# A change to a kernel

A Trainium2 kernel in raw Bass. Each change is traced through the code before it is run; then its result is given, and at the end why.

## The inputs

From the reference program:

~~~python
D_MODEL = 1024
BATCH = 1
SEQ = 256
DEPTH = 1
CHUNK = 64
D_RNN = 1280
H_RNN = 16
RNN_BLOCK = D_RNN // H_RNN
CONV_A = 4
LRU_C = 8.0
H_ATT = 16
HEAD_DIM = 64
D_ATT = H_ATT * HEAD_DIM
Q_BLOCK = 128
D_FF = 3 * D_MODEL
CONV_F = 3
N_BRANCH = 2
D_IN = 2 * D_RNN + 3 * D_ATT + H_ATT + N_BRANCH * D_MODEL
RMS_EPS = 1e-6
DEPTH_2 = 2
N_MIXERS = 2
N_A_LAYERS = (DEPTH_2 + 1) // 2
N_B_LAYERS = DEPTH_2 // 2
HGRN_EXPAND = 128
HGRN_HEADS = D_MODEL // HGRN_EXPAND
HGRN_FDIM = HGRN_HEADS * HGRN_EXPAND
HGRN_IDIM = D_MODEL // HGRN_HEADS
HGRN_CHUNK = 64
ATTN_HEADS = 8
ATTN_HEAD_DIM = D_MODEL // ATTN_HEADS
MOBA_BLOCK = 256
MOBA_TOPK = 3
MOBA_QCHUNK = 32
REL_BUCKETS = 32
REL_MAX_DISTANCE = 1024
D_FF_2 = -(-(8 * D_MODEL) // (3 * 256)) * 256
_drawn_inputs = setup_inputs
def setup_inputs(seed=0):
    out = dict(first_inputs(seed))
    for name, value in second_inputs(seed + 1).items():
        if name != "x":
            out[name + "_2"] = value
    return out
def setup_inputs(seed=0):
    import zlib
    import numpy as np
    out = dict(_drawn_inputs(seed))
    spreads = {}
    factors = {'b_rg_a': 8.0,
     'b_rg_x': 8.0,
     'b_merge': 8.0,
     'conv_f_b': 5.976,
     'norm_mix_2': 6.742,
     'norm_ffn_2': 4.567,
     'hgrn_lb_logits_2': 8.0,
     'hgrn_out_norm_2': 8.0,
     'final_norm_2': 2.832}
    for name, (base, spread) in spreads.items():
        noise = np.random.default_rng([zlib.crc32(name.encode()), seed]).standard_normal(out[name].shape)
        drawn = base * np.exp(spread * noise) if base else spread * noise
        out[name] = __import__('jax').numpy.asarray(drawn.astype(out[name].dtype))
    for name, factor in factors.items():
        out[name] = (out[name] * factor).astype(out[name].dtype)
    return out
~~~

## The kernel

This version passes the check below. Parts that the changes do not touch are left out, as marked.

~~~python
from contextlib import ExitStack
import concourse.bass as bass
from concourse import mybir
F32 = mybir.dt.float32
F32R = mybir.dt.float32r
I32 = mybir.dt.int32
ACT = mybir.ActivationFunctionType
ALU = mybir.AluOpType
AX = mybir.AxisListType
P = 128
S = 256
D = 1024
C = D // P
D_RNN = 1280
R = D_RNN // P
RNN_BLOCK = 80
H_FOX, DH_FOX = 16, 64
H_MOBA, DH_MOBA = 8, 128
BUCKETS = 32
F1 = 3 * D // P
F2 = 2816 // P
EPS = 1e-6
LRU_C = 8.0
NEG = -1.0e30
BLK = 8
RING = 4
BANKS = 4
HI_AHEAD, LO_AHEAD = 4, 3
PHASES = [("xa", R, R), ("v", C, C), ("gates", 8, 0), ("ga", R, R), ("qk", 2 * C, 2 * C), ("sa", C, C), ("sb", C, C),
# ... lines 30 to 33 left out
PART, TILE = {}, {}
# ... lines 35 to 38 left out
PARTS, TILES = _p, _t
GATE_IN = [[0, 1], [0, 1, 2], [1, 2, 3], [2, 3, 4], [3, 4]]
GATE_PARTS = [[0, 1, 2], [3, 4]]
COLS, NCOL = {}, 0
# ... lines 43 to 48 left out
EXT = 3 * P
LEVELS = 8
UNITS = 82
def build(nc, stream, par_d, x_d, wf_d, table_d, onehot_d, ident_d, mask_d, lmask_d, out_d):
    scr = nc.dram_tensor("bias_rows", [H_MOBA, P, EXT], F32, kind="Internal")
    with ExitStack() as ctx:
        def sb(name, shape, dt=F32):
            return ctx.enter_context(nc.sbuf_tensor(name, shape, dt))
        def sem(name):
            return ctx.enter_context(nc.semaphore(name))
# ... lines 59 to 63 left out
        u_hi = sb("u_hi", [P, F1, S], F32R)
        u_lo = sb("u_lo", [P, F1, S], F32R)
        F = sb("work", [P, UNITS, S])
        par = sb("par", [P, NCOL])
        der = sb("derived", [P, 66])
        ident = sb("ident", [P, P])
# ... lines 70 to 75 left out
        ncum = sb("ncum", [H_FOX, S])
        cum_t = sb("cum_t", [P, 2, H_FOX])
        bank = [ctx.enter_context(nc.psum_tensor(f"bank{i}", [P, 512], F32)) for i in range(8)]
        def flat(ap):
            return ap.rearrange("p u t -> p (u t)")
        X = F[:, 52:60, :]
        RSTD = F[:, 81, :]
        SQT, ACC, SQL = F[:, 24, :], F[:, 25, :], F[:, 26, :]
        M = F[:, 12:20, :]
        SQ, HT = F[:, 60:68, :], F[:, 32:40, :]
        ext = flat(F[0:H_MOBA, 60:62, :])[:, 0:EXT]
        onehot = flat(F[0:BUCKETS, 44:46, :])[:, 0:EXT]
        table = F[0:BUCKETS, 46, 0:H_MOBA]
        XA, GA, XC = F[:, 0:10, :], F[:, 0:10, :], F[:, 10:20, :]
        Q, K, V = F[:, 20:28, :], F[:, 28:36, :], F[:, 36:44, :]
        WF_HI, WF_LO = (u[:, 2 * R + 2, 0:C * H_FOX] for u in (u_hi, u_lo))
        CUM_HI, CUM_LO = u_hi[0:H_FOX, 2 * R, :], u_lo[0:H_FOX, 2 * R, :]
        EYE_R = u_hi[0:H_FOX, 2 * R + 1, 0:H_FOX]
        SGA, SGB = F[:, 44:52, :], F[:, 52:60, :]
        RG, IG, ASQ = F[:, 60:70, :], F[:, 70:80, :], F[:, 48:50, :]
        PRA, PRB = F[:, 70:78, :], F[:, 0:8, :]
        UB, YB, GB, PB, GR = F[:, 0:4, :], F[:, 4:8, :], F[:, 8:10, :], F[:, 10:12, :], F[:, 0:2, :]
        FG, CUM, KK, QS = F[:, 0:8, :], F[:, 8:16, :], F[:, 16:24, :], F[:, 24:32, :]
        INP, OG = F[:, 32:40, :], F[:, 40:48, :]
        LM = flat(F[:, 48:52, :]).bitcast(I32).rearrange("p (l t) -> p l t", l=LEVELS)
        EB = [F[:, 0:8, :], F[:, 60:68, :]]
        PD = F[:, 68:76, :].rearrange("p u (z t) -> p (u z) t", z=2)
        PX = F[:, 76:80, :].rearrange("p u (z t) -> p (u z) t", z=2)
        ONES_ROW = F[:, 80, :]
        OC, OH = F[:, 8:16, :], F[:, 16:24, :]
        MQ, MK, MV = F[:, 0:8, :], F[:, 8:16, :], F[:, 32:40, :]
        BIAS = flat(F[:, 68:80, :]).rearrange("p (h e) -> p h e", h=H_MOBA)
        def col(name, c=0):
            return par[:, COLS[name] + c:COLS[name] + c + 1]
        def dcol(name, e):
            return par[:, bass.ds(e + COLS[name], 1)]
        D_SP, D_NSP, D_LB, D_1LB, D_T, D_E, D_EPS = 0, 10, 20, 28, 36, 46, 63
        touch = der[:, 62:63]
        RCOL = der[:, 64:66]
        landed = [sem(f"part_landed{i}") for i in range(RING)]
        hi_ready, lo_ready = sem("hi_ready"), sem("lo_ready")
        part_done, evacuated = sem("part_done"), sem("evacuated")
        x_in = [sem(f"x_half_in{i}") for i in range(2)]
        par_in, wf_in, tab_in, cst_in, x_back, lm_in, bias_in = (
            sem(n) for n in ("par_in", "wf_in", "table_in", "const_in", "x_back", "lmask_in", "bias_in"))
        ext_out, out_done = sem("bias_rows_out"), sem("out_done")
        ones_ready = sem("ones_ready")
        sq_ready, stat_done, rms_ready, rstd_ready = (
            sem(n) for n in ("square_ready", "stat_done", "rms_ready", "rstd_ready"))
        ht_ready, hh_ready, hl_ready, x_ready = sem("h_ready"), sem("h_hi_ready"), sem("h_lo_ready"), sem("x_ready")
        post_t, post_pool = sem("post_scaled"), sem("post_scaled_by_pool")
        ext_mm, ext_ready = sem("bias_rows_made"), sem("bias_rows_ready")
        act_step, dve_step, pool_step = sem("act_step"), sem("dve_step"), sem("pool_step")
        der_ready, sp_ln, lb_exp = sem("derived_ready"), sem("softplus_ln"), sem("lb_exp")
        f_mm, f_ln, cum_ready, cumt_mm, cumt_ready, cum_split = (
            sem(n) for n in ("f_mm", "f_ln", "cum_ready", "cum_t_mm", "cum_t_ready", "cum_split"))
        tap_done, taps_done, xch_ready, xcl_ready = (
            sem(n) for n in ("tap_done", "taps_done", "xc_hi_ready", "xc_lo_ready"))
        gates_evac, ix_done, tanh_done, decay_done, gain_done, root_done, scan_done, ya_done, yah, yal = (
            sem(n) for n in ("gates_evac", "ix_done", "tanh_done", "decay_done", "gain_done", "root_done",
                             "scan_done", "ya_done", "ya_hi_ready", "ya_lo_ready"))
        s_mm, s_evac, mx_done, negmax, exp_done, rsum_done, p_ready, pt_mm, pt_copied, pv_mm, y_hi, y_lo = (
            sem(n) for n in ("scores_mm", "scores_evac", "max_done", "negmax_ready", "exp_done", "rsum_ready",
                             "probs_ready", "probs_t_mm", "probs_t_copied", "pv_mm", "y_hi_ready", "y_lo_ready"))
        merged, mh, ml = sem("merged"), sem("merged_hi"), sem("merged_lo")
        pair_free, gate_ready, uh_ready, ul_ready = (
            sem(n) for n in ("pair_free", "gate_ready", "u_hi_ready", "u_lo_ready"))
        f_ready, k_ready, logf_ready, hcum_ready = sem("f_ready"), sem("k_ready"), sem("logf_ready"), sem("hcum_ready")
# ... lines 144 to 159 left out
        def lin(i, m, c):
            return c if isinstance(i, int) else i * m + c
        class Chain:
            def __init__(self, eng, s):
                self.eng, self.s, self.n = eng, s, 0
            def wait(self, ins):
                ins.then_inc(self.s, 1)
                self.n += 1
                self.eng.wait_ge(self.s, self.n)
        NORMS = {n: i for i, n in enumerate(["mix", "post", "ffn", "post2", "n0", "o", "f0", "n1", "f1", "final"])}
        X_SRC = {"ffn": (x_ready, 0), "n0": (x_ready, C), "f0": (x_ready, 2 * C), "n1": (evacuated, TILE["down1"]),
                 "f1": (evacuated, TILE["mo"]), "final": (evacuated, TILE["down2"])}
        PAIR_SUMS = ["mix", "ffn", "n0"]
        POOL_SUMS = ["post", "post2", "o", "f0", "n1", "f1", "final"]
        LAST_BY_ACT = ["post", "post2", "final"]
        NEXT = {"mix": "mix_pre", "ffn": "ffn_pre", "n0": "norm_mix", "f0": "norm_ffn", "n1": "norm_mix",
                "f1": "norm_ffn"}
        GAIN0 = {"mix": 0, "ffn": 0, "n0": 0, "f0": 0, "n1": C, "f1": C}
        SCANS = {}
        for t in range(R):
            SCANS.setdefault(H_FOX + 5 + (2 * t + 1) // 3, []).append(t)
        H_COUNT = {n: 8 * i for i, n in enumerate(["mix", "ffn", "n0", "f0", "n1", "f1"])}
# ... lines 182 to 190 left out
            def load(i, c):
                sp.wait_ge(lo_ready, lin(i, RING, c) - RING + 1)
                src = (stream[bass.ds(lin(i, RING, c), 1), :, :].rearrange("o p f -> p (o f)")
                       if not isinstance(i, int) else stream[c])
                sp.dma_start(raw[:, c % RING, :], src).then_inc(landed[c % RING], 16)
# ... lines 196 to 201 left out
        def _(act):
            A = nc.scalar.activation
            def hi(i, m, c):
                if isinstance(i, int) and c >= PARTS:
                    return
                slot = c % RING
                act.wait_ge(landed[slot], lin(i, 16 * m // RING, 16 * (c // RING + 1)))
                A(w_hi[:, slot, :], raw[:, slot, :], ACT.Copy).then_inc(hi_ready, 1)
            def multiplied(c, i=0, m=0):
                act.wait_ge(part_done, lin(i, m, c + 1))
            def out_of(t):
                return bank[t % BANKS][:, 0:S]
            def rms(norm, columns=False):
                act.wait_ge(stat_done, NORMS[norm] + 1)
                A(RSTD, bank[4][:, 0:S], ACT.Sqrt, scale=1.0 / D, bias=der[:, D_EPS:D_EPS + 1]).then_inc(rms_ready, 1)
                if columns:
                    A(RCOL, bank[4][:, S:S + 2], ACT.Sqrt, scale=1.0 / D,
                      bias=der[:, D_EPS:D_EPS + 1]).then_inc(col_rms, 1)
            def split(norm, c):
                if norm == "mix":
                    act.wait_ge(x_in[2 * c // C], 16)
                else:
                    act.wait_ge(X_SRC[norm][0], X_SRC[norm][1] + c + 1)
                A(h_hi[:, c, :], X[:, c, :], ACT.Copy, scale=col(NEXT[norm], GAIN0[norm] + c)).then_inc(hh_ready, 1)
                if norm in ("ffn", "n0"):
                    A(SQ[:, c, :], X[:, c, :], ACT.Square).then_inc(sq_ready, 1)
# ... lines 228 to 272 left out
            def logarithms():
                act.wait_ge(act_step, 5)
                A(az, az, ACT.Ln, bias=1.0).then_inc(f_ln, 1)
                A(der[:, D_SP:D_SP + R], e_lam, ACT.Ln, bias=1.0).then_inc(sp_ln, 1)
            lam, e_lam = par[:, COLS["lam"]:COLS["lam"] + R], der[:, D_T:D_T + R]
            z, az = att_s[0:H_FOX, 0, 0:S], att_s[0:H_FOX, 1, 0:S]
            def token_pair(name, n, dst, scale):
                multiplied(PART[name] + n + 1)
                for tok in range(2):
                    src = out_of(TILE[name] + n + tok)
                    A(dst[:, 4 * tok + n // 2, :], src, ACT.Copy, scale=scale[:, tok:tok + 1]).then_inc(evacuated, 1)
                for j in range(2):
                    hi(0, 0, PART[name] + n + j + HI_AHEAD)
# ... lines 286 to 303 left out
            def lru_decay(t):
                act.wait_ge(ix_done, t + 1)
                act.wait_ge(gates_evac, R + t + 1)
                A(XC[:, t, :], RG[:, t, :], ACT.Tanh, scale=der[:, D_SP + t:D_SP + t + 1]).then_inc(tanh_done, 1)
                act.wait_ge(tanh_done, t + 1)
                A(RG[:, t, :], RG[:, t, :], ACT.Exp, scale=der[:, D_NSP + t:D_NSP + t + 1]).then_inc(decay_done, 1)
# ... lines 310 to 314 left out
            def lru_gelu():
                act.wait_ge(ga_normed, R)
                A(GA, GA, ACT.Gelu_apprx_tanh).then_inc(gelu_done, 1)
            def lru_root():
                act.wait_ge(gain_done, R)
                A(XC, XC, ACT.Sqrt).then_inc(root_done, 1)
            def lru_out(t):
                act.wait_ge(ya_done, t + 1)
                A(u_hi[:, R + t, :], GA[:, t, :], ACT.Copy).then_inc(yah, 1)
            def exps(n):
                b = n % 2
                act.wait_ge(negmax, n + 1)
                for j, (a, e) in enumerate([(0, P), (P, EXT)]):
                    A(att_s[:, b, a:e], att_s[:, b, a:e], ACT.Exp, bias=stat_s[:, b, 2 + j:3 + j],
                      accum_out=stat_s[:, b, 4 + j:5 + j]).then_inc(exp_done, 1)
            def copy_pt(n):
                act.wait_ge(pt_mm, n + 1)
                if n >= 2:
                    act.wait_ge(pv_mm, n - 1)
                A(att_pt[:, n % 2, :], bank[6][:, 0:EXT], ACT.Copy).then_inc(pt_copied, 1)
            def head_out(n, t):
                act.wait_ge(pv_mm, n + 1)
                A(u_hi[:, t, :], bank[7][:, 0:S], ACT.Copy).then_inc(y_hi, 1)
            def merge_gate(n):
                act.wait_ge(evacuated, TILE["sa"] + n + 1)
                dst = (SGA if n < C else SGB)[:, n % C, :]
                A(dst, dst, ACT.Sigmoid, bias=col("b_merge", n)).then_inc(sg_ready, 1)
# ... lines 342 to 455 left out
            def feed(name, per, norm):
                for j in range(per * C):
                    multiplied(PART[name] + j)
                    if j < per * C - 1:
                        hi(0, 0, PART[name] + j + HI_AHEAD)
                    if j % per == per - 1:
                        split(norm, j // per)
                hi(0, 0, PART[name] + per * C - 1 + HI_AHEAD)
            def swiglu(name):
                with act.Fori(0, 2 * F2 // 4) as i:
                    A(touch, touch, ACT.Silu)
                    for j in range(4):
                        multiplied(PART[name] + j, i, 4)
                        if j % 2:
                            act.wait_ge(evacuated, lin(i, 4, TILE[name] + j))
                            A(GB[:, j // 2, :], GR[:, j // 2, :], ACT.Silu).then_inc(gate_ready, 1)
                        hi(i, 4, PART[name] + j + HI_AHEAD)
# ... lines 473 to 528 left out
        def _(dve):
            v = nc.vector
            chain = Chain(dve, dve_step)
            def lo(i, m, c):
                if isinstance(i, int) and c >= PARTS:
                    return
                slot = c % RING
                dve.wait_ge(hi_ready, lin(i, m, c + 1))
                v.tensor_tensor(w_lo[:, slot, :], raw[:, slot, :], w_hi[:, slot, :].bitcast(F32),
                                ALU.subtract).then_inc(lo_ready, 1)
            def multiplied(c, i=0, m=0):
                dve.wait_ge(part_done, lin(i, m, c + 1))
            def out_of(t):
                return bank[t % BANKS][:, 0:S]
            def step(name, j):
                lo(0, 0, PART[name] + j + LO_AHEAD)
            def columns(n):
                dve.wait_ge(col_mm, n)
                v.tensor_copy(RCOL, bank[4][:, S:S + 2]).then_inc(col_ready, 1)
            def rstd(norm, with_columns=False):
                dve.wait_ge(rms_ready, NORMS[norm] + 1)
                v.reciprocal(RSTD, RSTD).then_inc(rstd_ready, 1)
                if with_columns:
                    dve.wait_ge(col_rms, 1)
                    v.reciprocal(RCOL, RCOL).then_inc(col_ready, 1)
                dve.wait_ge(rstd_ready, NORMS[norm] + 1)
            def h_low(norm, c):
                dve.wait_ge(hh_ready, H_COUNT[norm] + c + 1)
                v.scalar_tensor_tensor(out=h_lo[:, c, :], in0=X[:, c, :], scalar=col(NEXT[norm], GAIN0[norm] + c),
                                       in1=h_hi[:, c, :].bitcast(F32), op0=ALU.mult,
                                       op1=ALU.subtract).then_inc(hl_ready, 1)
            def normed(dst, t):
                v.tensor_tensor(dst, out_of(t), RSTD, ALU.mult).then_inc(evacuated, 1)
            def add_normed(norm, gain, n0, after):
                rstd(norm)
                def scaled(c):
                    if c % 2 == 0:
                        dve.wait_ge(evacuated, TILE["wo" if norm == "post" else "down"] + c + 1)
                        v.tensor_tensor(M[:, c, :], M[:, c, :], RSTD, ALU.mult).then_inc(post_t, 1)
                scaled(0)
                for c in range(C):
# ... lines 570 to 589 left out
            for r, l in enumerate((l0, l1)):
                v.tensor_tensor(der[:, D_E + C * r:D_E + C * r + C], l, der[:, D_LB:D_LB + C],
                                ALU.subtract).then_inc(der_ready, 1)
            dve.wait_ge(wf_in, 16)
            v.tensor_copy(WF_HI, wf[:, :]).then_inc(wf_split, 1)
            dve.wait_ge(wf_split, 1)
            v.tensor_tensor(WF_LO, wf[:, :], WF_HI.bitcast(F32), ALU.subtract).then_inc(wf_split, 1)
            lo(0, 0, 2)
            step("xa", 0)
            rstd("mix")
            for p in range(R // 2):
# ... lines 601 to 609 left out
                for j in (1, 2, 3):
                    for t in pair:
# ... lines 612 to 615 left out
                        ins = v.scalar_tensor_tensor(out=XC[:, t, j:S], in0=XA[:, t, 0:S - j],
                                                     scalar=col("conv_w", (3 - j) * R + t), in1=XC[:, t, j:S],
                                                     op0=ALU.mult, op1=ALU.add)
                        ins.then_inc(taps_done if j == 3 else tap_step, 1)
            def parameters():
                lam = par[:, COLS["lam"]:COLS["lam"] + R]
# ... lines 622 to 630 left out
                chain.wait(v.tensor_tensor(e1, e0, e1, ALU.add))
                chain.wait(v.reciprocal(e1, e1))
                chain.wait(v.tensor_tensor(der[:, D_LB:D_LB + C], e0, e1, ALU.mult))
                v.tensor_scalar(der[:, D_1LB:D_1LB + C], der[:, D_LB:D_LB + C], -1.0, 1.0, ALU.mult,
                                ALU.add).then_inc(der_ready, 1)
            def forget_sums():
                dve.wait_ge(f_ln, 1)
                z, az = att_s[0:H_FOX, 0, 0:S], att_s[0:H_FOX, 1, 0:S]
                chain.wait(v.tensor_scalar(z, z, 0.0, None, ALU.min))
                chain.wait(v.tensor_tensor(az, az, z, ALU.subtract))
                chain.wait(v.memset(z, 1.0))
                v.tensor_tensor_scan(ncum[:, :], z, az, 0.0, ALU.mult, ALU.add).then_inc(cum_ready, 1)
            for n in range(C):
                step("v", n)
                if n == 0:
                    dve.wait_ge(f_mm, 1)
                    v.tensor_tensor(att_s[0:H_FOX, 0, 0:S], bank[7][0:H_FOX, 0:S], RSTD[0:H_FOX, :],
                                    ALU.mult).then_inc(f_normed, 1)
            for n in range(8):
                step("gates", n)
                if n == 0:
                    forget_sums()
                if n == 4:
                    parameters()
            def lru_gain(t):
                dve.wait_ge(square_done, t + 1)
                v.scalar_tensor_tensor(out=XC[:, t, :], in0=ASQ[:, t % 2, :], scalar=1.0, in1=XC[:, t, :],
                                       op0=ALU.add, op1=ALU.mult).then_inc(gain_done, 1)
            def lru_scan(t):
                dve.wait_ge(b_done, t + 1)
                v.tensor_tensor_scan(XC[:, t, :], RG[:, t, :], IG[:, t, :], 0.0, ALU.mult,
                                     ALU.add).then_inc(scan_done, 1)
            def lru_lo(t):
                dve.wait_ge(yah, t + 1)
                v.tensor_tensor(u_lo[:, R + t, :], GA[:, t, :], u_hi[:, R + t, :].bitcast(F32),
                                ALU.subtract).then_inc(yal, 1)
            def maxima(n):
                b = n % 2
                dve.wait_ge(s_evac, 2 * n + 2)
                for j, (a, e) in enumerate([(0, P), (P, EXT)]):
                    v.tensor_reduce(stat_s[:, b, j:j + 1], att_s[:, b, a:e], AX.X, ALU.max).then_inc(mx_done, 1)
                dve.wait_ge(mx_done, 2 * n + 2)
                v.tensor_scalar(stat_s[:, b, 2:4], stat_s[:, b, 0:2], -1.0, None, ALU.mult).then_inc(negmax, 1)
            def probabilities(n):
                b = n % 2
                dve.wait_ge(exp_done, 2 * n + 2)
                v.reciprocal(stat_s[:, b, 6:8], stat_s[:, b, 4:6]).then_inc(rsum_done, 1)
                dve.wait_ge(rsum_done, n + 1)
                for j, (a, e) in enumerate([(0, P), (P, EXT)]):
                    v.tensor_scalar(att_s[:, b, a:e], att_s[:, b, a:e], stat_s[:, b, 6 + j:7 + j], None,
                                    ALU.mult).then_inc(p_ready, 1)
            def head_low(t, count):
                dve.wait_ge(y_hi, count)
                v.tensor_tensor(u_lo[:, t, :], bank[7][:, 0:S], u_hi[:, t, :].bitcast(F32),
                                ALU.subtract).then_inc(y_lo, 1)
            def fox_shift(n):
                b = n % 2
                dve.wait_ge(s_mm, n + 1)
                if n >= 2:
                    dve.wait_ge(pt_mm, n - 1)
                for j, (a, e) in enumerate([(0, P), (P, EXT)]):
                    v.scalar_tensor_tensor(out=att_s[:, b, a:e], in0=bank[4 + b][:, a:e], scalar=cum_t[:, j, n:n + 1],
                                           in1=mask[:, a:e], op0=ALU.add, op1=ALU.add).then_inc(s_evac, 1)
            dve.wait_ge(cst_in, 32)
            for t in range(R):
                step("ga", t)
                if t >= 1:
                    lru_gain(t - 1)
                if t == 4:
                    dve.wait_ge(cumt_mm, 1)
                    v.tensor_scalar(cum_t[:, :, :], bank[7][:, 0:2 * H_FOX].rearrange("p (b h) -> p b h", b=2), -1.0,
                                    None, ALU.mult).then_inc(cumt_ready, 1)
            dve.wait_ge(cumt_ready, 1)
            dve.wait_ge(evacuated, TILE["qk"])
            for s in range(4 * C):
                step("qk", s)
# ... lines 707 to 709 left out
                    head_low((s - 6) // 2, (s - 6) // 2 + 1)
                for t in SCANS.get(s, []):
                    lru_scan(t)
                for t in SCANS.get(s - 3, []):
                    lru_lo(t)
                multiplied(PART["qk"] + s)
                t = s // 2 % C
                if s >= 2 * C:
                    normed((SGA if s < 3 * C else SGB)[:, s % C, :], TILE["qk"] + s)
                elif s % 2:
                    normed(K[:, t, :], TILE["qk"] + s)
                else:
                    v.scalar_tensor_tensor(out=Q[:, t, :], in0=out_of(TILE["qk"] + s), scalar=DH_FOX ** -0.5, in1=RSTD,
                                           op0=ALU.mult, op1=ALU.mult).then_inc(evacuated, 1)
                if s == 0:
                    lru_gain(R - 1)
                if 0 <= s - 2 < H_FOX:
                    fox_shift(s - 2)
                    maxima(s - 2)
            dve.wait_ge(sg_ready, 2 * C)
            for t in range(C):
                last = (R * t + R - 1) // BLK
                for n in range((R * t - 1) // BLK + 1 if t else 0, last + 1):
                    step("pa", n)
                multiplied(PART["pa"] + last)
                v.tensor_tensor(PRA[:, t, :], out_of(TILE["pa"] + t), SGA[:, t, :], ALU.mult).then_inc(evacuated, 1)
            def merged_low(t):
                dve.wait_ge(mh, t + 1)
                v.tensor_tensor(h_lo[:, t, :], PRA[:, t, :], h_hi[:, t, :].bitcast(F32), ALU.subtract).then_inc(ml, 1)
            for t in range(C):
                step("pb", t)
                if t >= 1:
                    merged_low(t - 1)
                multiplied(PART["pb"] + t)
                v.tensor_tensor(PRB[:, t, :], out_of(TILE["pb"] + t), SGB[:, t, :], ALU.mult).then_inc(evacuated, 1)
                dve.wait_ge(evacuated, TILE["pb"] + t + 1)
                v.tensor_tensor(PRA[:, t, :], PRA[:, t, :], PRB[:, t, :], ALU.add).then_inc(merged, 1)
# ... lines 747 to 750 left out
            add_normed("post", "mix_post", 0, "ffn")
            def up_pair(i, p, first=False):
                pair = (2 * p, 2 * p + 1)
                for j in pair:
# ... lines 755 to 779 left out
            def gate_key(t):
                dve.wait_ge(f_raw, t + 1)
                v.tensor_scalar(FG[:, t, :], FG[:, t, :], der[:, D_1LB + t:D_1LB + t + 1],
                                der[:, D_LB + t:D_LB + t + 1], ALU.mult, ALU.add).then_inc(f_ready, 1)
                dve.wait_ge(f_ready, t + 1)
                v.tensor_scalar(KK[:, t, :], FG[:, t, :], -1.0, 1.0, ALU.mult, ALU.add).then_inc(k_ready, 1)
# ... lines 786 to 805 left out
            def halves(ap, l):
                w = flat(ap).rearrange("p (n b) -> p n b", b=2 ** l)
                return w[:, :, 0:2 ** (l - 1)], w[:, :, 2 ** (l - 1):]
            def level_args(l):
                low, _ = halves(CUM, l)
                elow, _ = halves(EB[l % 2], l)
                n, h = low.shape[1], low.shape[2]
                mid = low[:, :, h - 1:h].to_broadcast([P, n, h])
                if l >= 3:
                    dve.wait_ge(lev_mm, 4 + 2 * (l - 2))
                v.tensor_tensor(elow, mid, low, ALU.subtract).then_inc(arg_ready, 1)
            def level_keys(l):
                klow, _ = halves(KK, l)
                elow, _ = halves(EB[l % 2], l)
                dve.wait_ge(dec_ready, l)
                v.tensor_tensor(elow, elow, klow, ALU.mult).then_inc(x_low, 1)
# ... lines 822 to 855 left out
            for c in range(C + 1):
# ... lines 857 to 861 left out
                if c >= 1:
                    dve.wait_ge(oh_hi, c)
                    v.tensor_tensor(u_lo[:, c - 1, :], OH[:, c - 1, :], u_hi[:, c - 1, :].bitcast(F32),
                                    ALU.subtract).then_inc(oh_lo, 1)
            for t in range(3):
                step("ho", t)
# ... lines 868 to 880 left out
            def add_branch(name, per, norm):
                for j in range(per * C):
                    step(name, j)
                    t = j // per
                    if j % per == 0 and t >= 1 and norm != "final":
                        h_low(norm, t - 1)
                    if j % per == per - 1:
                        multiplied(PART[name] + j)
                        v.tensor_tensor(X[:, t, :], X[:, t, :], out_of(TILE[name] + t), ALU.add).then_inc(evacuated, 1)
                if norm != "final":
                    h_low(norm, C - 1)
            def swiglu(name, norm, pairs0):
                step(name, 0)
                rstd(norm)
                def pair_tile(i, j, first=False):
                    multiplied(PART[name] + j, i, 4)
                    if j % 2 == 0:
                        dve.wait_ge(pair_free, lin(i, 2, pairs0 + j // 2 + 1))
                    normed(YB[:, j, :] if j % 2 else GR[:, j // 2, :], TILE[name] + j)
                    if not first:
                        lo(i, 4, PART[name] + j + LO_AHEAD)
# ... lines 902 to 915 left out
            def moba_shift(h):
                n, b = H_FOX + h, h % 2
                dve.wait_ge(s_mm, n + 1)
                dve.wait_ge(pt_mm, n - 1)
                for j, (a, e) in enumerate([(0, P), (P, EXT)]):
                    v.scalar_tensor_tensor(out=att_s[:, b, a:e], in0=bank[4 + b][:, a:e], scalar=DH_MOBA ** -0.5,
                                           in1=BIAS[:, h, a:e], op0=ALU.mult, op1=ALU.add).then_inc(s_evac, 1)
# ... lines 923 to 946 left out
            for c in range(C):
                if c % 4 != 3:
                    dve.wait_ge(fin_scaled, c + 1)
                    v.tensor_tensor(HT[:, c, :], HT[:, c, :], RSTD, ALU.mult).then_inc(ht_ready, 1)
        @block.gpsimd
        def _(pool):
            g = nc.gpsimd
            chain = Chain(pool, pool_step)
            def pair_sums(norm):
                for c in range(1, C, 2):
                    pool.wait_ge(sq_ready, C * PAIR_SUMS.index(norm) + c + 1)
                    g.tensor_tensor(SQ[:, c, :], SQ[:, c, :], SQ[:, c - 1, :], ALU.add).then_inc(pair_sum, 1)
                    if c == 3:
                        pool.wait_ge(pair_sum, 5 * PAIR_SUMS.index(norm) + 2)
                        g.tensor_tensor(SQ[:, 3, :], SQ[:, 3, :], SQ[:, 1, :], ALU.add).then_inc(pair_sum, 1)
            pool.dma_start(onehot, onehot_d).then_inc(tab_in, 16)
            pool.dma_start(table, table_d).then_inc(tab_in, 16)
            pool.dma_start(wf[:, :], wf_d).then_inc(wf_in, 16)
            pool.dma_start(ident[:, :], ident_d).then_inc(cst_in, 16)
            pool.dma_start(mask[:, :], mask_d).then_inc(cst_in, 16)
            g.memset(ONES_ROW, 1.0).then_inc(one_row, 1)
            pair_sums("mix")
            for t in range(R):
                pool.wait_ge(xch_ready, t + 1)
                g.tensor_tensor(u_lo[:, t, :], XC[:, t, :], u_hi[:, t, :].bitcast(F32),
                                ALU.subtract).then_inc(xcl_ready, 1)
            pool.wait_ge(ext_ready, 1)
            pool.dma_start(bass.AP(tensor=scr, offset=0, ap=[[P * EXT, H_MOBA], [EXT, P], [1, EXT]]),
                           ext.rearrange("h (o e) -> h o e", o=1).to_broadcast([H_MOBA, P, EXT])).then_inc(ext_out, 16)
            pool.wait_ge(cst_in, 32)
            g.tensor_copy(EYE_R, ident[0:H_FOX, 0:H_FOX]).then_inc(cum_split, 1)
            pool.wait_ge(cum_ready, 1)
            g.tensor_copy(CUM_HI, ncum[:, :]).then_inc(cum_split, 1)
            pool.wait_ge(cum_split, 2)
            g.tensor_tensor(CUM_LO, ncum[:, :], CUM_HI.bitcast(F32), ALU.subtract).then_inc(cum_split, 1)
            for t in range(R):
                pool.wait_ge(gates_evac, t + 1)
                pool.wait_ge(xcl_ready, R)
                g.tensor_tensor(IG[:, t, :], IG[:, t, :], XC[:, t, :], ALU.mult).then_inc(ix_done, 1)
            for t in range(R):
                pool.wait_ge(decay_done, t + 1)
                if t >= 2:
                    pool.wait_ge(gain_done, t - 1)
                g.tensor_tensor(ASQ[:, t % 2, :], RG[:, t, :], RG[:, t, :], ALU.mult).then_inc(square_done, 1)
                pool.wait_ge(evacuated, TILE["ga"] + t + 1)
                g.tensor_tensor(GA[:, t, :], GA[:, t, :], RSTD, ALU.mult).then_inc(ga_normed, 1)
            pool.wait_ge(root_done, 1)
            for t in range(R + 2):
# ... lines 995 to 1007 left out
            def squares(norm, src, count, n0):
                N = C - 1 if norm in LAST_BY_ACT else C
                for c in range(N):
# ... lines 1011 to 1013 left out
                    else:
                        chain.wait(g.tensor_tensor(SQT, src[:, c, :], src[:, c, :], ALU.mult))
                        ins = g.tensor_tensor(ACC, ACC, SQT, ALU.add)
                        if c < N - 1:
                            chain.wait(ins)
                        else:
                            ins.then_inc(acc_ready, 1)
            def half_scaled(norm):
                pool.wait_ge(rstd_ready, NORMS[norm] + 1)
                for c in range(1, C, 2):
                    g.tensor_tensor(M[:, c, :], M[:, c, :], RSTD, ALU.mult).then_inc(post_pool, 1)
            def products(i, pair, pairs0, tiles_ready, t0):
                pool.wait_ge(gate_ready, lin(i, 2, pairs0 + pair + 1))
                pool.wait_ge(tiles_ready, lin(i, 4, t0 + 2 * pair + 2))
                g.tensor_tensor(PB[:, pair, :], GB[:, pair, :], YB[:, 2 * pair + 1, :], ALU.mult).then_inc(pair_free, 1)
                pool.wait_ge(pair_free, lin(i, 2, 2 + pairs0 + pair + 1))
                dst_h, dst_l = u_hi[:, bass.ds(i * 2 + pair, 1), :], u_lo[:, bass.ds(i * 2 + pair, 1), :]
                g.tensor_copy(dst_h, PB[:, pair:pair + 1, :]).then_inc(uh_ready, 1)
                pool.wait_ge(uh_ready, lin(i, 2, pairs0 + pair + 1))
                g.tensor_tensor(dst_l, PB[:, pair:pair + 1, :], dst_h.bitcast(F32), ALU.subtract).then_inc(ul_ready, 1)
            def swiglu(name, pairs0):
                with pool.Fori(0, F2 // 2) as i:
                    for pair in range(2):
                        products(i, pair, pairs0, evacuated, TILE[name])
# ... lines 1038 to 1046 left out
            def halves(ap, l):
                w = flat(ap).rearrange("p (n b) -> p n b", b=2 ** l)
                return w[:, :, 0:2 ** (l - 1)], w[:, :, 2 ** (l - 1):]
            def level_args(l):
                low, up = halves(CUM, l)
                n, h = low.shape[1], low.shape[2]
                if l >= 3:
                    pool.wait_ge(lev_mm, 4 + 2 * (l - 2))
                g.tensor_tensor(halves(EB[l % 2], l)[1], up, low[:, :, h - 1:h].to_broadcast([P, n, h]),
                                ALU.subtract).then_inc(arg_up, 1)
            pool.wait_ge(hcum_ready, C)
            level_args(1)
# ... lines 1059 to 1077 left out
            for c in range(3, C, 4):
                g.tensor_tensor(HT[:, c, :], HT[:, c, :], RSTD, ALU.mult).then_inc(ht_pool, 1)
        @block.tensor
        def _(pe):
            mm = nc.tensor.matmul
            def three(out, slot, b, r_hi, r_lo, start, stop):
                s = slice(b * P, (b + 1) * P)
                mm(out, w_hi[:, slot, s], r_hi, start=start, stop=False)
                mm(out, w_hi[:, slot, s], r_lo, start=False, stop=False)
                return mm(out, w_lo[:, slot, s], r_hi, start=False, stop=stop)
            def free_bank(i, m, t):
                if t >= BANKS or not isinstance(i, int):
                    pe.wait_ge(evacuated, lin(i, m, t - BANKS + 1))
            def tile(i, c, t, x_hi=h_hi, x_lo=h_lo, low=None, n0=0, blocks=range(BLK)):
                if blocks[0] == 0:
                    pe.wait_ge(lo_ready, lin(i, 4, c + 1))
                    free_bank(i, 4, t)
                for b in blocks:
                    if low is not None:
                        pe.wait_ge(low, n0 + b + 1)
                    last = three(bank[t % BANKS][:, 0:S], c % RING, b, x_hi[:, b, :], x_lo[:, b, :], b == 0,
                                 b == BLK - 1)
                if blocks[-1] == BLK - 1:
                    last.then_inc(part_done, 1)
            def tiles(c, t, n, x_hi=h_hi, x_lo=h_lo):
                with pe.Fori(0, n // 4) as i:
                    for j in range(4):
                        tile(i, c + j, t + j, x_hi, x_lo)
            def stat(norm, columns=False):
                pe.wait_ge(acc_ready, POOL_SUMS.index(norm) + 1)
                last = mm(bank[4][:, 0:S], ones[:, :], ACC, start=True, stop=norm not in LAST_BY_ACT)
                if norm in LAST_BY_ACT:
                    pe.wait_ge(last_sq, LAST_BY_ACT.index(norm) + 1)
                    last = mm(bank[4][:, 0:S], ones[:, :], SQL, start=False, stop=True)
                if columns:
                    for tok in range(2):
                        last = mm(bank[4][:, S + tok:S + tok + 1], ACC[:, tok * P:(tok + 1) * P], ones[:, 0:1],
                                  start=True, stop=True)
                last.then_inc(stat_done, 1)
            def keep_clock(n):
                for _ in range(n):
                    mm(bank[5][:, S:S + P], ones[:, :], ones[:, :], start=True, stop=True)
            def pair_stat(norm):
                for n, b in ((3, 3), (4, 5), (5, 7)):
                    pe.wait_ge(pair_sum, 5 * PAIR_SUMS.index(norm) + n)
                    last = mm(bank[4][:, 0:S], ones[:, :], SQ[:, b, :], start=(b == 3), stop=(b == C - 1))
                last.then_inc(stat_done, 1)
            def columns(norm):
                pe.wait_ge(rstd_ready, NORMS[norm] + 1)
                for tok in range(2):
                    last = mm(bank[4][:, S + tok:S + tok + 1], RSTD[0:1, tok * P:(tok + 1) * P], ones[0:1, 0:1],
                              start=True, stop=True)
                last.then_inc(col_mm, 1)
            def after_norm(norm, name, n):
# ... lines 1132 to 1134 left out
                for b in range(BLK):
                    pe.wait_ge(hl_ready, H_COUNT[norm] + b + 1)
                    for j in range(2):
                        last = three(bank[(t + j) % BANKS][:, 0:S], (c + j) % RING, b, h_hi[:, b, :], h_lo[:, b, :],
# ... lines 1139 to 1182 left out
            pe.wait_ge(tab_in, 32)
            mm(bank[5][0:H_MOBA, 0:EXT], table, onehot, start=True, stop=True).then_inc(ext_mm, 1)
            for t in range(2, R):
                if t == 6:
# ... lines 1187 to 1189 left out
            for c in range(C):
# ... lines 1191 to 1193 left out
                last = mm(out, WF_LO[:, ws], h_hi[:, c, :], start=False, stop=(c == C - 1))
            last.then_inc(f_mm, 1)
            for n in range(0, C, 2):
                for tok in range(2):
# ... lines 1198 to 1200 left out
            for n in range(8):
# ... lines 1202 to 1212 left out
                last.then_inc(part_done, 1)
            pe.wait_ge(cst_in, 32)
            pe.wait_ge(cum_ready, 1)
            for b in range(2):
                last = nc.tensor.transpose(bank[7][:, b * H_FOX:(b + 1) * H_FOX], ncum[:, b * P:(b + 1) * P],
                                           ident[0:H_FOX, 0:H_FOX])
            last.then_inc(cumt_mm, 1)
            tiles(PART["ga"], TILE["ga"], 8)
            for t in range(8, R):
                tile(0, PART["ga"] + t, TILE["ga"] + t)
            def transposes(n):
                b = n % 2
                pe.wait_ge(p_ready, 2 * n + 2)
                if n >= 1:
                    pe.wait_ge(pt_copied, n)
                for j in range(3):
                    ks = slice(j * P, (j + 1) * P)
                    last = nc.tensor.transpose(bank[6][:, ks], att_s[:, b, ks], ident[:, :])
                last.then_inc(pt_mm, 1)
            def fox_scores(h):
                t, o, out = h // 2, h % 2 * DH_FOX, bank[4 + h % 2]
                pe.wait_ge(evacuated, TILE["qk"] + 2 * t + 2)
                if h >= 2:
                    pe.wait_ge(s_evac, 2 * h - 2)
                sel = EYE_R[:, h:h + 1].to_broadcast([H_FOX, P])
                for a, e, qb in ((0, P, 0), (P, EXT, 1)):
                    mm(out[:, a:e], Q[o:o + DH_FOX, t, qb * P:(qb + 1) * P], K[o:o + DH_FOX, t, 0:e - a],
                       start=True, stop=False)
                    mm(out[:, a:e], sel, CUM_HI[:, 0:e - a], start=False, stop=False)
                    last = mm(out[:, a:e], sel, CUM_LO[:, 0:e - a], start=False, stop=True)
                last.then_inc(s_mm, 1)
            def values(n, out, vt):
                pe.wait_ge(pt_copied, n + 1)
                pt = att_pt[:, n % 2, :]
                mm(out[:, 0:P], vt(0), pt[:, 0:P], start=True, stop=True)
                mm(out[:, P:S], vt(0), pt[:, P:2 * P], start=True, stop=False)
                mm(out[:, P:S], vt(1), pt[:, 2 * P:EXT], start=False, stop=True).then_inc(pv_mm, 1)
            def fox_values(h):
                if h >= 2 and h % 2 == 0:
                    pe.wait_ge(y_lo, h // 2)
                o = h % 2 * DH_FOX
                values(h, bank[7][o:o + DH_FOX, 0:S],
                       lambda kb: flat(V[:, 4 * kb:4 * kb + 4, :])[:, h * DH_FOX:(h + 1) * DH_FOX])
            pe.wait_ge(gates_evac, 2 * R)
            pe.wait_ge(cumt_ready, 1)
            pe.wait_ge(cum_split, 3)
            for s in range(3 * C):
                tile(0, PART["qk"] + s, TILE["qk"] + s)
                if 0 <= s - 4 < H_FOX:
                    transposes(s - 4)
                if 0 <= s - 2 < H_FOX:
                    fox_scores(s - 2)
                if 0 <= s - 5 < H_FOX:
                    fox_values(s - 5)
            tiles(PART["sb"], TILE["sb"], C)
            for t in range(C):
                for k in range(R):
                    n, b = divmod(R * t + k, BLK)
# ... lines 1271 to 1306 left out
            def diagonal_mm():
                for g in range(4):
                    for j in range(4):
                        c, tok = (4 * g + j) // 2, slice(j % 2 * P, (j % 2 + 1) * P)
                        last = mm(bank[4 + g][:, j * P:(j + 1) * P], KK[:, c, tok], QS[:, c, tok], start=True,
                                  stop=True)
                    last.then_inc(lev_mm, 1)
            def across_mm():
                for g in range(2):
                    pe.wait_ge(lev_sel, 4 + 2 * (LEVELS - 3) + g + 1)
                    for j in range(4):
                        c = 4 * g + j
                        last = mm(bank[4 + g][:, j * P:(j + 1) * P], EB[0][:, c, 0:P], EB[0][:, c, P:S], start=True,
                                  stop=True)
                    last.then_inc(lev_mm, 1)
# ... lines 1322 to 1343 left out
            for c in range(C):
# ... lines 1345 to 1347 left out
                def it(tok):
                    return flat(INP[:, 4 * tok:4 * tok + 4, :])[:, c * P:(c + 1) * P]
                mm(out[:, 0:P], it(0), PD[:, 2 * c, :], start=True, stop=True)
                mm(out[:, P:S], it(0), PX[:, c, :], start=True, stop=False)
                mm(out[:, P:S], it(1), PD[:, 2 * c + 1, :], start=False, stop=True).then_inc(o_mm, 1)
            tile(0, PART["ho"], TILE["ho"], u_hi, u_lo, low=oh_lo)
            for t in (1, 2):
# ... lines 1355 to 1365 left out
            def moba_scores(h):
                out = bank[4 + h % 2]
                pe.wait_ge(evacuated, TILE["mqk"] + 2 * h + 2)
                pe.wait_ge(s_evac, 2 * (H_FOX + h) - 2)
                mm(out[:, 0:P], MQ[:, h, 0:P], MK[:, h, 0:P], start=True, stop=True)
                mm(out[:, P:EXT], MQ[:, h, P:S], MK[:, h, :], start=True, stop=True).then_inc(s_mm, 1)
            def moba_values(h):
                pe.wait_ge(y_lo, C + h)
                values(H_FOX + h, bank[7][:, 0:S], lambda kb: flat(MV[:, 4 * kb:4 * kb + 4, :])[:, h * P:(h + 1) * P])
# ... lines 1375 to 1385 left out
            def first(t, blocks):
                tile(0, PART["mo"] + t, TILE["mo"] + t, u_hi, u_lo, y_lo, C, blocks)
# ... lines 1388 to 1402 left out
def bucket_of(dist):
    import math
    import numpy as np
    exact = BUCKETS // 2
    n = np.maximum(dist, 0)
    nf = np.maximum(n, exact).astype(np.float32)
    large = exact + (np.log(nf / np.float32(exact)) / np.float32(math.log(1024 / exact))
                     * np.float32(BUCKETS - exact)).astype(np.int32)
    return np.where(n < exact, n, np.minimum(large, BUCKETS - 1))
def kernel(**inputs):
# ... lines 1413 to 1416 left out
    def parts_of(w):
        k, n = w.shape
        per = -(-k // (BLK * P))
        out = np.zeros((n // P, per, P, BLK, P), np.float32)
        for j in range(per):
            rows = w[j * BLK * P:(j + 1) * BLK * P]
            kb = rows.shape[0] // P
            out[:, j, :, :kb, :] = rows.reshape(kb, P, n // P, P).transpose(2, 1, 0, 3)
        return out.reshape(-1, P, BLK * P)
    def packed(w):
        k, n = w.shape
        b = w.reshape(k // P, P, n // P, P).transpose(2, 0, 1, 3).reshape(-1, BLK, P, P)
        return b.transpose(0, 2, 1, 3).reshape(-1, P, BLK * P)
    def gate_parts(w):
        out = np.zeros((2, 2, P, BLK, P), np.float32)
        for g in range(2):
            dense = np.zeros((5 * P, 5 * P), np.float32)
            for h in range(8):
                s = slice(h * RNN_BLOCK, (h + 1) * RNN_BLOCK)
                dense[s, s] = w[8 * g + h]
            for n, tiles in enumerate(GATE_PARTS):
                blocks = [(f, o) for o in tiles for f in GATE_IN[o]]
                for b, (f, o) in enumerate(blocks):
                    out[g, n, :, b, :] = dense[f * P:(f + 1) * P, o * P:(o + 1) * P]
        return out.reshape(4, P, BLK * P)
    def paired(w):
        k, n = w.shape
        return w.reshape(k, 2, n // (2 * P), P).transpose(0, 2, 1, 3).reshape(k, n)
# ... lines 1445 to 1459 left out
    def cols(x):
        return x.reshape(-1, P).T
# ... lines 1462 to 1474 left out
    ident = np.eye(P, dtype=np.float32)
# ... lines 1476 to 1484 left out
    aps = [nc.dram_tensor("in_" + n, x.shape, mybir.dt.from_np(x.dtype), kind="ExternalInput").ap()
           for n, x in arrays.items()]
    out = nc.dram_tensor("out", (P, C, S), F32, kind="ExternalOutput").ap()
# ... lines 1488 to 1492 left out
~~~

## The check

Each version is built for the chip and then run in the instruction-level simulator with its race detector on. The run must end, and the outputs must be finite and agree with the reference within bounds. A version can fail by a data race, a semaphore race, a deadlock, NaN or inf, wrong values, a read of memory that it has not written, or a refusal by the build. The simulator fills memory that was never written with NaN and refuses most reads of bytes that still belong to an earlier tile. The race detector takes semaphore waits and drains, with what follows from them, as order. Queue order serves between TensorE's matmuls and transposes, except in the row-tile case below; on another engine it does not order a compute instruction's write after an earlier compute instruction's read, whatever the distance. It also counts as data races, when nothing orders them, two engines on one PSUM bank and 32-partition quadrant, reads included; two matmuls from different row tiles of one tiling mode into one bank and quadrant; and two Pool instructions in which different Q7 cores both read or both write the same 16 partitions, the cores being counted from each operand's start partition. A wait on an engine's compute instruction covers its earlier compute instructions. Most reads of SBUF or PSUM bytes last written under another tensor's name are refused, padding included.

## Change 1, to the kernel above

~~~diff
--- before.py
+++ after.py
@@ -87,10 +87,11 @@
         onehot = flat(F[0:BUCKETS, 44:46, :])[:, 0:EXT]
         table = F[0:BUCKETS, 46, 0:H_MOBA]
         XA, GA, XC = F[:, 0:10, :], F[:, 0:10, :], F[:, 10:20, :]
-        Q, K, V = F[:, 20:28, :], F[:, 28:36, :], F[:, 36:44, :]
+        QZ = [F[:, 20:28, :], F[:, 52:60, :]]
+        K, V = F[:, 28:36, :], F[:, 36:44, :]
         WF_HI, WF_LO = (u[:, 2 * R + 2, 0:C * H_FOX] for u in (u_hi, u_lo))
-        CUM_HI, CUM_LO = u_hi[0:H_FOX, 2 * R, :], u_lo[0:H_FOX, 2 * R, :]
-        EYE_R = u_hi[0:H_FOX, 2 * R + 1, 0:H_FOX]
+        CUM_TWO, EYE_R = u_hi[:, 2 * R, :], u_hi[:, 2 * R + 1, 0:H_FOX]
+        CUM_HI, CUM_LO = u_hi[0:H_FOX, 2 * R, :], u_hi[32:32 + H_FOX, 2 * R, :]
         SGA, SGB = F[:, 44:52, :], F[:, 52:60, :]
         RG, IG, ASQ = F[:, 60:70, :], F[:, 70:80, :], F[:, 48:50, :]
         PRA, PRB = F[:, 70:78, :], F[:, 0:8, :]
@@ -127,8 +128,9 @@
         ext_mm, ext_ready = sem("bias_rows_made"), sem("bias_rows_ready")
         act_step, dve_step, pool_step = sem("act_step"), sem("dve_step"), sem("pool_step")
         der_ready, sp_ln, lb_exp = sem("derived_ready"), sem("softplus_ln"), sem("lb_exp")
-        f_mm, f_ln, cum_ready, cumt_mm, cumt_ready, cum_split = (
-            sem(n) for n in ("f_mm", "f_ln", "cum_ready", "cum_t_mm", "cum_t_ready", "cum_split"))
+        f_mm, f_ln, cum_ready, cumt_mm, cumt_ready, cum_split, cum_zero, cum_eye, qz_zero = (
+            sem(n) for n in ("f_mm", "f_ln", "cum_ready", "cum_t_mm", "cum_t_ready", "cum_split", "cum_zeroed", "head_rows",
+                             "queries_zeroed"))
         tap_done, taps_done, xch_ready, xcl_ready = (
             sem(n) for n in ("tap_done", "taps_done", "xc_hi_ready", "xc_lo_ready"))
         gates_evac, ix_done, tanh_done, decay_done, gain_done, root_done, scan_done, ya_done, yah, yal = (
@@ -640,6 +642,14 @@
                 chain.wait(v.tensor_tensor(az, az, z, ALU.subtract))
                 chain.wait(v.memset(z, 1.0))
                 v.tensor_tensor_scan(ncum[:, :], z, az, 0.0, ALU.mult, ALU.add).then_inc(cum_ready, 1)
+                dve.wait_ge(cum_zero, 2)
+                dve.wait_ge(cum_ready, 1)
+                v.tensor_copy(CUM_HI, ncum[:, :]).then_inc(cum_split, 1)
+                dve.wait_ge(cum_split, 1)
+                v.tensor_tensor(CUM_LO, ncum[:, :], CUM_HI.bitcast(F32), ALU.subtract).then_inc(cum_split, 1)
+                dve.wait_ge(cst_in, 32)
+                for o in (0, 32):
+                    v.tensor_copy(EYE_R[o:o + H_FOX, :], ident[o:o + H_FOX, o:o + H_FOX]).then_inc(cum_eye, 1)
             for n in range(C):
                 step("v", n)
                 if n == 0:
@@ -719,8 +729,12 @@
                 elif s % 2:
                     normed(K[:, t, :], TILE["qk"] + s)
                 else:
-                    v.scalar_tensor_tensor(out=Q[:, t, :], in0=out_of(TILE["qk"] + s), scalar=DH_FOX ** -0.5, in1=RSTD,
-                                           op0=ALU.mult, op1=ALU.mult).then_inc(evacuated, 1)
+                    for o in (0, DH_FOX):
+                        rows = slice(o, o + DH_FOX)
+                        ins = v.scalar_tensor_tensor(out=QZ[o // DH_FOX][rows, t, :], in0=out_of(TILE["qk"] + s)[rows, :],
+                                                     scalar=DH_FOX ** -0.5, in1=RSTD[rows, :], op0=ALU.mult,
+                                                     op1=ALU.mult)
+                    ins.then_inc(evacuated, 1)
                 if s == 0:
                     lru_gain(R - 1)
                 if 0 <= s - 2 < H_FOX:
@@ -965,6 +979,8 @@
             pool.dma_start(ident[:, :], ident_d).then_inc(cst_in, 16)
             pool.dma_start(mask[:, :], mask_d).then_inc(cst_in, 16)
             g.memset(ONES_ROW, 1.0).then_inc(one_row, 1)
+            g.memset(CUM_TWO.bitcast(F32), 0.0).then_inc(cum_zero, 1)
+            g.memset(EYE_R.bitcast(F32), 0.0).then_inc(cum_zero, 1)
             pair_sums("mix")
             for t in range(R):
                 pool.wait_ge(xch_ready, t + 1)
@@ -973,12 +989,10 @@
             pool.wait_ge(ext_ready, 1)
             pool.dma_start(bass.AP(tensor=scr, offset=0, ap=[[P * EXT, H_MOBA], [EXT, P], [1, EXT]]),
                            ext.rearrange("h (o e) -> h o e", o=1).to_broadcast([H_MOBA, P, EXT])).then_inc(ext_out, 16)
-            pool.wait_ge(cst_in, 32)
-            g.tensor_copy(EYE_R, ident[0:H_FOX, 0:H_FOX]).then_inc(cum_split, 1)
-            pool.wait_ge(cum_ready, 1)
-            g.tensor_copy(CUM_HI, ncum[:, :]).then_inc(cum_split, 1)
-            pool.wait_ge(cum_split, 2)
-            g.tensor_tensor(CUM_LO, ncum[:, :], CUM_HI.bitcast(F32), ALU.subtract).then_inc(cum_split, 1)
+            pool.wait_ge(hh_ready, C)
+            pool.wait_ge(hl_ready, C)
+            for q in QZ:
+                g.memset(q, 0.0).then_inc(qz_zero, 1)
             for t in range(R):
                 pool.wait_ge(gates_evac, t + 1)
                 pool.wait_ge(xcl_ready, R)
@@ -1230,16 +1244,14 @@
                     last = nc.tensor.transpose(bank[6][:, ks], att_s[:, b, ks], ident[:, :])
                 last.then_inc(pt_mm, 1)
             def fox_scores(h):
-                t, o, out = h // 2, h % 2 * DH_FOX, bank[4 + h % 2]
+                t, out = h // 2, bank[4 + h % 2]
                 pe.wait_ge(evacuated, TILE["qk"] + 2 * t + 2)
                 if h >= 2:
                     pe.wait_ge(s_evac, 2 * h - 2)
-                sel = EYE_R[:, h:h + 1].to_broadcast([H_FOX, P])
+                sel = EYE_R[:, h:h + 1].to_broadcast([P, P])
                 for a, e, qb in ((0, P, 0), (P, EXT, 1)):
-                    mm(out[:, a:e], Q[o:o + DH_FOX, t, qb * P:(qb + 1) * P], K[o:o + DH_FOX, t, 0:e - a],
-                       start=True, stop=False)
-                    mm(out[:, a:e], sel, CUM_HI[:, 0:e - a], start=False, stop=False)
-                    last = mm(out[:, a:e], sel, CUM_LO[:, 0:e - a], start=False, stop=True)
+                    mm(out[:, a:e], QZ[h % 2][:, t, qb * P:(qb + 1) * P], K[:, t, 0:e - a], start=True, stop=False)
+                    last = mm(out[:, a:e], sel, CUM_TWO[:, 0:e - a], start=False, stop=True)
                 last.then_inc(s_mm, 1)
             def values(n, out, vt):
                 pe.wait_ge(pt_copied, n + 1)
@@ -1255,7 +1267,9 @@
                        lambda kb: flat(V[:, 4 * kb:4 * kb + 4, :])[:, h * DH_FOX:(h + 1) * DH_FOX])
             pe.wait_ge(gates_evac, 2 * R)
             pe.wait_ge(cumt_ready, 1)
-            pe.wait_ge(cum_split, 3)
+            pe.wait_ge(cum_split, 2)
+            pe.wait_ge(cum_eye, 2)
+            pe.wait_ge(qz_zero, 2)
             for s in range(3 * C):
                 tile(0, PART["qk"] + s, TILE["qk"] + s)
                 if 0 <= s - 4 < H_FOX:
~~~

### Trace

1. The hunks, in order.
- Views: `Q` becomes `QZ[0]` (units 20:28 of `F`) and `QZ[1]` (units 52:60, also named `X` and `SGB`).
- `CUM_TWO` and `EYE_R` span 128 partitions of `u_hi` rows 20 and 21; `CUM_LO` moves to `u_hi[32:48, 20, :]`.
- New semaphores `cum_zero`, `cum_eye`, `qz_zero`.
- DVE `forget_sums` now writes `CUM_HI`, `CUM_LO` and two blocks of `EYE_R`.
- DVE writes each query tile in two halves, into `QZ[0]` rows 0:64 and `QZ[1]` rows 64:128.
- Pool zeroes `CUM_TWO` and `EYE_R` through `.bitcast(F32)`.
- Pool loses the split and its waits on `cst_in`, `cum_ready`, `cum_split`; it gains waits on `hh_ready`, `hl_ready` and two memsets of `QZ`.
- `fox_scores` uses full 128-row matmuls, two per range, into `bank[4 + h % 2]`.
- PE waits on `cum_split` 2, `cum_eye` 2, `qz_zero` 2.

2. Arithmetic of the selector. For head h, `sel[k, m] = EYE_R[k, h]`. `ident[0:16, 0:16]` puts a 1 at row h, and `ident[32:48, 32:48]` a 1 at row 32+h. All other rows are zero from the memsets. The product is `CUM_HI[h] + CUM_LO[h]`, as before. For h=3: t=1, `QZ[1]`, rows 64:128 hold the head and rows 0:64 are zero, so the other head's keys drop out. The values agree.

3. Legality of the DVE instructions. `v.tensor_tensor(CUM_LO, ncum[:, :], CUM_HI.bitcast(F32), ...)` has both SBUF inputs at partition 0 and its output at 32. The Trainium skill, "VectorE: DVE Perf Modes", states that the compiler compares the start partitions of the SBUF inputs, and these are equal. The `EYE_R` copies start at 0 and 32 on both sides. The second query half has `in0` in PSUM, `in1=RSTD[64:128]` and the output at 64, with one PSUM input only. Each is an allowed form.

4. Order of the split. `dve.wait_ge(cum_zero, 2)` puts both memsets before the DVE writes. `cum_ready` 1 and `cum_split` 1 cover the two same-engine reads after writes. `cum_split` now has two increments, both from DVE, and PE waits for 2. The Pool memsets come before any Pool wait, so no cycle forms. `cst_in` 32 needs both DMAs, which Pool issues unconditionally. Closed.

5. Dtype of the zeroed bytes. Matmul operands `sel` and `CUM_TWO` are F32R, and part of their bytes is now last written as F32 by a memset. Every other printed writer of an F32R operand writes through the F32R view. Whether the build refuses an F32 producer for an F32R matmul operand, the Trainium skill does not say. This stays a risk and is not a finding.

6. The memset of `QZ[1]` against readers of `X` in norm "mix".
- DVE `h_low` reads `X[:, c]` and increments `hl_ready`; `H_COUNT["mix"]` is 0, so `pool.wait_ge(hl_ready, C)` covers c = 0..7.
- ACT `split` reads `X` for `h_hi`, covered by `hh_ready` 8.
- The "mix" squares are left out, but `pair_sums("mix")` waits for `sq_ready` up to 8 (c=7) earlier on Pool.
- The `x_in` DMAs precede those readers.
Units 20:28 also hold `SQT, ACC, SQL`, which serve `POOL_SUMS` norms from "post" on, later than this point. The reload signalled by `x_back` is left out; it must already follow `SGB`. No race here.

7. Do the `QZ` memsets precede DVE's query writes? DVE has no wait on `qz_zero`. At s=0 it runs `multiplied(PART["qk"])`, a wait on `part_done`. PE increments that from `tile(0, PART["qk"], ...)`, issued after `pe.wait_ge(qz_zero, 2)`. The chain Pool to PE to DVE closes it.

8. Lifetime of `QZ[1]` against `SGB`. DVE at s ≥ 24 writes `SGB[:, s % 8]`, which is `QZ[1][:, s % 8]`.
- s=24 writes unit 52, last read by `fox_scores(1)` at PE step 3.
- s=31 writes unit 59, last read by `fox_scores(15)` at PE step 17.
DVE ran `fox_shift(15)` at s=17 with `dve.wait_ge(s_mm, 16)`, the last matmul of head 15. All reads of `QZ[1]` are complete by then. DVE's own writes to `QZ[1]` end at s=14 and are covered through `evacuated` and `s_mm`. Closed.

9. The `evacuated` count. One increment per query tile remains, on the second half. A wait on it covers the first half by the check's rule. For h=0 PE waits `TILE["qk"] + 2`, after s=1; for h=15, `+16`, after s=15. Bank release by `free_bank` also follows both halves. The two DVE halves write disjoint bytes.

10. PSUM flags in `fox_scores`. Range 0:128 gets `start=True` then `stop=True`; range 128:384 starts a new group in the same bank. The Trainium skill, "PSUM — Partial Sum Buffer", states that a first matmul clears the bits, not the data, and the first group is already finished. All matmuls now use the full array, so row tiles play no part. For qb=1, `e - a` is 256, matching `S`.

11. Waits removed from Pool. `cst_in` 32 and `cum_ready` 1 no longer precede the `IG` loop. That loop overwrites units 70:80 after `gates_evac` and `xcl_ready`, and it reads neither `ident` nor `ncum`. ACT and PE learned nothing about `ncum` through Pool that PE does not wait for itself: `pe.wait_ge(cum_ready, 1)` and `pe.wait_ge(cst_in, 32)` stand.

12. Pool neighbours and cores. The memsets span 128 partitions from partition 0, so each Q7 core writes its own 16. Rows 20 and 21 of `u_hi` differ from row 22 (`WF_HI`). The two `QZ` memsets touch disjoint units, and units 44:47 (`onehot`, `table`) and 60:62 (`ext`) lie outside them. Later Pool writes to `u_hi` rows 20 and 21 in `products` come after the attention phase, as they did when `CUM_HI` and `EYE_R` lived there.

13. Deadlock. Pool waits on `hh_ready` 8 and `hl_ready` 8 after `xch_ready`, which needs "xa" matmuls that themselves waited on `hl_ready`. `qz_zero` precedes the `IG` loop and depends on nothing from "qk". DVE reaches `cum_eye` in gates step 0, far ahead of PE's wait. No cycle.

14. Weighing. The printed lines show no race, no unmet wait and no change of value. The riskiest new access is DVE's write into `QZ[1]`, between Pool's memset and the reuse as `SGB`; `pe.wait_ge(qz_zero, 2)` closes the first side and `dve.wait_ge(s_mm, n + 1)` the second. The open risk is step 5, a build refusal of F32 memsets feeding F32R matmul operands, which no printed line decides. On the printed lines the forecast is a pass, with H as the main alternative.

Verdict before the run: it passes the check (chance of passing: 52 in 100).

### Result

The version passed the check. It also gave the right result on a Trainium2 chip.

## Why change 1 passed

A near version failed with a data race:

~~~text
RaceCondition: Serialization hazard (Pool instruction with Q7 core 2 reading SBUF partitions 32-47 then Pool instruction with Q7 core 0 reading SBUF partitions 32-47): the earlier instruction is Pool instruction #28 and engine Pool is only synchronized with Pool instructions through #18 when the current instruction issues; two Q7 cores both reading, or both writing, the same 16 SBUF partitions at the same time can corrupt data and hang the Pool engine (seen on trn2 hardware). Make the Pool engine wait for the earlier instruction's completion before it issues the current one.
Earlier instruction:
[cut]
~~~

From that version to this one:

~~~diff
--- before.py
+++ after.py
@@ -648,4 +648,7 @@
                 dve.wait_ge(cum_split, 1)
                 v.tensor_tensor(CUM_LO, ncum[:, :], CUM_HI.bitcast(F32), ALU.subtract).then_inc(cum_split, 1)
+                dve.wait_ge(cst_in, 32)
+                for o in (0, 32):
+                    v.tensor_copy(EYE_R[o:o + H_FOX, :], ident[o:o + H_FOX, o:o + H_FOX]).then_inc(cum_eye, 1)
             for n in range(C):
                 step("v", n)
@@ -987,12 +990,8 @@
             pool.dma_start(bass.AP(tensor=scr, offset=0, ap=[[P * EXT, H_MOBA], [EXT, P], [1, EXT]]),
                            ext.rearrange("h (o e) -> h o e", o=1).to_broadcast([H_MOBA, P, EXT])).then_inc(ext_out, 16)
-            pool.wait_ge(cst_in, 32)
-            pool.wait_ge(cum_zero, 2)
-            for o in (0, 32):
-                g.tensor_copy(EYE_R[o:o + H_FOX, :], ident[o:o + H_FOX, o:o + H_FOX]).then_inc(cum_eye, 1)
             pool.wait_ge(hh_ready, C)
             pool.wait_ge(hl_ready, C)
-            for o, q in ((0, QZ[1]), (DH_FOX, QZ[0])):
-                g.memset(q[o:o + DH_FOX, :, :], 0.0).then_inc(qz_zero, 1)
+            for q in QZ:
+                g.memset(q, 0.0).then_inc(qz_zero, 1)
             for t in range(R):
                 pool.wait_ge(gates_evac, t + 1)
~~~

The risky place is the block at partition 32, `EYE_R[32:48]` copied from `ident[32:48, 32:48]`. The rule comes from the check and the message: cores are counted from each operand's start partition, and two Pool instructions in which different Q7 cores both read, or both write, the same 16 partitions must be separated by a wait or an explicit drain. On trn2 this has been seen to corrupt data and hang the engine, as the message says; the near version was not run on a chip.

The near version ran `g.tensor_copy(EYE_R[o:o + H_FOX, :], ...)` on Pool. For o=32, core 0 reads partitions 32-47, while core 2 reads them in any operand spanning 128 partitions from 0. The earlier instruction, #28, is cut from the message. It is likely one of the `u_lo[:, t, :]` subtractions, since Pool had not yet waited on `xcl_ready`. The original kernel's copy started at partition 0, so core 0 kept partitions 0-15.

Here the copies are `v.tensor_copy` on VectorE, after `dve.wait_ge(cum_zero, 2)` and `dve.wait_ge(cst_in, 32)`. All four new Pool memsets start at partition 0 and span 128, as in `g.memset(q, 0.0)`. The near version's memset at o=64 would likely meet the same rule for writes (not run).

The trace in hindsight. Step 12 decided the case: every new Pool instruction starts at partition 0 and spans 128, so each core keeps its own 16 partitions. It did not note that the copy at partition 32 escapes this rule only because it runs on VectorE, and step 14 ranked `QZ[1]` as riskiest instead. The result settles step 5: the build accepted the F32 memsets under the F32R operands, and the chip gave the right result. Step 6 rested on left-out lines for the "mix" squares and the `x_back` reload, and step 13 on the left-out call that ties the "xa" matmuls to `hl_ready`.

To carry over. When a change adds a Pool instruction with an operand that starts at a partition other than 0, count the Q7 cores from that start and compare with every Pool instruction, earlier or later, that no wait or explicit drain of Pool separates from it, reads against reads and writes against writes.
